# A change to a kernel

A Trainium2 kernel in raw Bass. Each change is traced through the code before it is run; then its result is given, and at the end why.

## The inputs

From the reference program:

~~~python
D_MODEL = 1024
BATCH = 1
SEQ = 128
DEPTH = 2
DEC_BATCH = 1
DEC_SEQ = 256
PAST_LEN = 128
GRID_W = 64
D_CONV = 512
CONV_K = 31
N_HEADS = 8
QK_NOPE = 64
QK_ROPE = 32
QK_DIM = QK_NOPE + QK_ROPE
V_DIM = 64
Q_LORA = 256
KV_LORA = 128
N_GROUPS = 4
EXPERTS_PER_GROUP = 4
N_EXPERTS = N_GROUPS * EXPERTS_PER_GROUP
TOP_K_IN_GROUP = 2
D_EXPERT = 256
ROPE_BASE = 10000.0
Q_BLOCK = 128
EPS = 1e-6
IN_W = 2 * D_CONV + Q_LORA + KV_LORA + QK_ROPE + 2 * D_MODEL
kernel_name = 'hybrid_conv_mla_hmoe_diffusion_step'
~~~

The reference program's inputs, by name, type and shape:

~~~text
x_prompt: float32 [1, 128, 1024]
x_sample: float32 [1, 256, 1024]
cache_ckv: float32 [1, 2, 128, 128]
cache_krope: float32 [1, 2, 128, 32]
c: float32 [1, 1024]
c_ctx: float32 [1024]
w_ada: float32 [2, 1024, 6144]
b_ada: float32 [2, 6144]
norm1: float32 [2, 1024]
w_in: float32 [2, 1024, 3488]
q_lora_norm: float32 [2, 256]
w_uq: float32 [2, 256, 768]
kv_lora_norm: float32 [2, 128]
w_ukv: float32 [2, 128, 1024]
q_norm: float32 [2, 96]
k_norm: float32 [2, 96]
w_o: float32 [2, 512, 1024]
conv_dw: float32 [2, 31, 512]
conv_dw_b: float32 [2, 512]
conv_ln_g: float32 [2, 512]
conv_ln_b: float32 [2, 512]
w_pw2: float32 [2, 512, 1024]
w_out: float32 [2, 1024, 1024]
norm2: float32 [2, 1024]
w_group: float32 [2, 1024, 4]
b_group: float32 [2, 4]
w_expert: float32 [2, 1024, 16]
b_expert: float32 [2, 16]
w1: float32 [2, 16, 1024, 256]
w3: float32 [2, 16, 1024, 256]
w2: float32 [2, 16, 256, 1024]
~~~

## The kernel

This version passes the check below. Parts that the changes do not touch are left out, as marked.

~~~python
from contextlib import ExitStack
import numpy as np
import concourse.bass as bass
from concourse import mybir
F32 = mybir.dt.float32
I32 = mybir.dt.int32
F32R = mybir.dt.float32r
ALU = mybir.AluOpType
ACT = mybir.ActivationFunctionType
AX_X = mybir.AxisListType.X
P = 128
LAYERS = 2
D = 1024
KD = D // P
CTX, LAT, PAST = 128, 256, 128
TOK = CTX + LAT
TT = TOK // P
# ... lines 18 to 30 left out
GROUPS, EPG = 4, 4
EXPERTS = GROUPS * EPG
# ... lines 33 to 37 left out
Z_W = U_W - 2 * HALF
# ... lines 39 to 41 left out
ADA_UNITS = 6 * D * KD // UNIT
ADA_FIRST = 2 * D * KD // UNIT
ADA_COLS = UNIT // KD
FIRST_STEPS = ADA_FIRST // 2
# ... lines 46 to 51 stand in the diff
def pre_stream(l):
    ada = iter([("ada", n) for n in range(ADA_FIRST, ADA_UNITS)])
    if l == 0:
        out = []
# ... lines 56 to 83 left out
PAIR = 2
# ... lines 85 to 112 left out
NR = GROUPS + EXPERTS
C_ID, C_ONE, C_TRI, C_SLOT, C_FOLD, C_ROPE, C_ORD, C_ADA = 0, 128, 256, 384, 512, 544, 544 + 64, 544 + 68
# ... lines 115 to 117 left out
QUAD = 32
QUADS = P // QUAD
# ... lines 120 to 174 left out
def pre_jobs():
    jobs = []
    def add(name, index, taker, bank=None):
        if bank is None:
            bank = add.next
            add.next = (add.next + 1) % add.banks
        jobs.append((name, index, bank, taker))
    add.next, add.banks = 1, ADA_BANK
# ... lines 183 to 216 left out
    add.next, add.banks = 0, ADA_BANK
    for c in range(KD):
        add("wo", c, "dve")
    add("srow", 0, "act")
# ... lines 221 to 230 stand in the diff
        add("hrow", c, "dve", 5 + c % 2 if c < KD - 1 else 0)
    add("rank", 0, "dve", 3)
    return jobs
JOBS = pre_jobs()
# ... lines 235 to 237 left out
TAKEN = {}
# ... lines 239 to 245 left out
def build(nc, wpre, wmoe, x0, cond, par_in, const_in, x_out, ckv_out, kr_out):
    ctx = ExitStack()
    with ctx:
# ... lines 249 to 279 left out
        rs = place("rs", Z_W, at=rs_at)
# ... lines 281 to 288 left out
        eps = place("eps", 2)
        counts = place("counts", 2 * LAYERS + 1, I32)
        rounds, before = counts[0:1, 0:LAYERS], counts[0:1, LAYERS:2 * LAYERS + 1]
# ... lines 292 to 295 left out
        XW = TOK + 2
        gates_at = region(2 * KD * TOK + 2 * KD)
        xa = v3(place("xa", KD * XW, at=gates_at + 4 * KD * TOK), KD)
        lrow = place("lrow", XW, at=gates_at)
# ... lines 300 to 366 left out
        at = [0]
# ... lines 368 to 372 left out
        lat_r = sm(6)
# ... lines 374 to 377 left out
        lg = v3(head_ss, TT)
# ... lines 379 to 396 left out
        pos = sm(TT)
# ... lines 398 to 411 left out
        ps = ctx.enter_context(nc.psum_tensor("ps", [P, 8, 512], F32))
        ident = const[:, C_ID:C_ID + P]
        ones = const[:, C_ONE:C_ONE + P]
        tri = const[:, C_TRI:C_TRI + P]
        slot_no = const[:, C_SLOT:C_SLOT + P]
        fold = const[:, C_FOLD:C_FOLD + QUAD]
# ... lines 418 to 422 left out
        route_w = pf("route_w").rearrange("p (c n) -> p c n", c=KD)
# ... lines 424 to 462 left out
        psum_full = sem("psum_full")
        taken = {"act": sem("psum_taken_by_act"), "dve": sem("psum_taken_by_dve")}
        sq_ready = sem("sq_ready")
        root_spread = sem("root_spread")
# ... lines 467 to 485 left out
        merged = sem("merged")
# ... lines 487 to 489 left out
        routed = sem("routed")
        ckv_stored = sem("ckv_stored")
        pick_ready = sem("pick_ready")
        pickT_full = sem("pickT_full")
# ... lines 494 to 525 left out
        def passes(eng, l):
            settle(eng)
            return eng.value_load(rounds[0:1, l:l + 1], min_val=1, max_val=3)
        def wait_full(eng, l, name, index=0):
            eng.wait_ge(psum_full, l * len(FULL_JOBS) + (FULL[(name, index)] + 1))
        def wait_taken(eng, l, name, index=0):
            who, n = TAKEN[(name, index)]
            eng.wait_ge(taken[who], l * N_TAKEN[who] + (n + 1))
# ... lines 534 to 539 left out
        def ps_of(name, index=0):
            return ps[:, JOBS[JOB[(name, index)]][2], :]
# ... lines 542 to 545 left out
        def make_hi(eng, l, base, use16, n):
# ... lines 547 to 551 left out
            nc.scalar.activation(w_hi[place_of(n)], slot(pre_slot(l, at)), ACT.Copy).then_inc(split_hi, 1)
# ... lines 553 to 560 left out
        def _(sp):
# ... lines 562 to 565 left out
            for l in range(LAYERS):
# ... lines 567 to 581 left out
                def experts(i, pair, layers_first=False):
                    split_base = splits_before(sp, l, i)
                    for m in range(PAIR_UNITS):
# ... lines 585 to 589 left out
                        sp.dma_start(slot(at), wmoe[l, pair, m]).then_inc(w_landed[at], 16)
# ... lines 591 to 593 left out
                sp.wait_ge(routed, l + 1)
# ... lines 595 to 608 left out
        def _(pool):
            pool.dma_start(par, par_in[0]).then_inc(par_loaded, 16)
            for l in range(LAYERS):
# ... lines 612 to 627 left out
                if l < LAYERS - 1:
                    pool.wait_ge(routed, l + 1)
                    pool.dma_start(par, par_in[l + 1]).then_inc(par_loaded, 16)
        @block.tensor
        def _(pe):
            mm = nc.tensor.matmul
# ... lines 634 to 651 left out
            def split_product(out, lhs, rhs, start=True, stop=True, await_chunk=None):
                n = len(lhs)
                for i, ((lh, ll), (rh, rl)) in enumerate(zip(lhs, rhs)):
                    if await_chunk is not None:
                        await_chunk(i)
# ... lines 657 to 680 left out
            for l in range(LAYERS):
# ... lines 682 to 684 left out
                def begin(name, index=0, source=None):
                    j = JOB[(name, index)]
                    bank = JOBS[j][2]
                    earlier = [(n, i) for n, i, b, _ in JOBS[:j] if b == bank][-1:] + ([source] if source else [])
                    last = {TAKEN[e][0]: e for e in sorted(earlier, key=lambda e: TAKEN[e][1])}
                    for e in last.values():
                        wait_taken(pe, l, *e)
                    return ps[:, bank, :]
# ... lines 693 to 722 left out
                    if n == end - 1:
                        m.then_inc(ada_full, 1)
                    held.append(raw_used)
                def square_sum():
# ... lines 727 to 742 stand in the diff
                    else:
                        wait_made(pe, base, SPLIT_AT[("lat", c // 4)])
                    n = place_of(SPLIT_AT[("lat", c // 4)])
                    a = c % 4 * LAT_W
                    w = [(w_hi[n][:, a:a + LAT_W], w_lo[n][:, a:a + LAT_W])]
                    pe.wait_ge(h_ready, l * KD + (c + 1))
                    for t in range(TT):
                        m = split_product(outs[t][:, 0:LAT_W], pairs(h_hi, h_lo, KD, t * P, (t + 1) * P)[c:c + 1],
                                          w, start=(c == 0), stop=(c == KD - 1))
                        if c == KD - 1:
                            m.then_inc(psum_full, 1)
                    if c % 4 == 3:
                        held.append(split_used)
                if l == 0:
# ... lines 757 to 761 left out
                    outs = [begin("lat", t) for t in range(TT)]
# ... lines 763 to 783 left out
                for c in range(KC):
                    w = split_unit("glu", c, KD)
                    for half, name in enumerate(("glu_a", "glu_b")):
                        out = begin(name, c)
                        split_product(out[:, 0:TOK], w(half * P, (half + 1) * P), tokens).then_inc(psum_full, 1)
# ... lines 789 to 791 left out
                    if c == LATT_AFTER:
                        for n in range(3):
                            out = begin("latT", n, source=("lat", TT - 1))
                            transposes(out, [cq[:, t, n * P:(n + 1) * P] if n < 2 else ckv[:, t, :] for t in range(TT)]
                                       ).then_inc(psum_full, 1)
# ... lines 797 to 799 left out
                for tap in range(TAPS):
                    for j in range(QUADS):
# ... lines 802 to 804 left out
                        if tap == TAPS - 1:
                            m.then_inc(psum_full, 1)
                w = raw_unit("uq", 0)
                for j in range(2 * TT):
# ... lines 809 to 811 left out
                    product(out[:, 0:n], [cqT[:, c, t * P:(t + 1) * P] for c in range(2)],
                            [w[:, c * H * QK + half * n:c * H * QK + (half + 1) * n] for c in range(2)]
                            ).then_inc(psum_full, 1)
                held.append(raw_used)
                w = raw_unit("ukv", 0)
                for t in range(KT):
                    for half, name in enumerate(("k", "v")):
                        out = begin(name, t, source=("latT", 2))
                        product(out[:, 0:512], [ckvT[:, t * P:(t + 1) * P]], [w[:, half * 512:(half + 1) * 512]]
                                ).then_inc(psum_full, 1)
                held.append(raw_used)
                out = begin("csum")
                wait_taken(pe, l, "cpart", QUADS - 1)
                for j in range(QUADS):
                    m = mm(out[QUAD * j:QUAD * (j + 1), 0:Z_W], fold, conv_parts[:, j, :], start=True, stop=True)
                m.then_inc(psum_full, 1)
                for c in range(KD):
                    w = split_unit("gate", c, KD)
                    for half in range(2):
                        out = begin("gate", 2 * c + half)
                        split_product(out[:, 0:TOK], w(half * P, (half + 1) * P), tokens).then_inc(psum_full, 1)
# ... lines 833 to 838 left out
                product(out[:, 0:Z_W], [ones] * KC, [z[:, c, :] for c in range(KC)]).then_inc(psum_full, 1)
                for n, (name, tiles) in enumerate((("qT", TT), ("kT", KT))):
                    pe.wait_ge(qk_ready, l * 2 + (n + 1))
                    for hd in range(H):
                        out = begin(name, hd)
                        transposes(out[0:QK, :], [q[:, t, hd, :] if n == 0 else k[:, t, hd, :] for t in range(tiles)]
                                   ).then_inc(psum_full, 1)
                    if n == 0:
                        out = begin("var")
                        pe.wait_ge(z_squared, l + 1)
                        product(out[:, 0:Z_W], [ones] * KC, [u[:, c, HALF:HALF + Z_W] for c in range(KC)]
                                ).then_inc(psum_full, 1)
                        ada_columns(batches_before(l, "ada") + 1)
                def scores(i):
# ... lines 853 to 856 left out
                    product(out[:, 0:n], [qT[0:QK, hd, t * P:(t + 1) * P]], [keys]).then_inc(psum_full, 1)
                def turn_probs(i):
# ... lines 859 to 865 left out
                    m.then_inc(psum_full, 1)
                def weigh(n):
# ... lines 868 to 877 left out
                    m.then_inc(psum_full if t == TT - 1 else pv_done, 1)
# ... lines 879 to 892 left out
                for c in range(4):
                    a, b = c * P, (c + 1) * P
                    split_product(ps_of("wo", c)[:, 0:TOK], [(hi[:, a:b], lo[:, a:b])], pairs(oT_hi, oT_lo, 4, 0, TOK)[3:],
                                  start=False).then_inc(psum_full, 1)
# ... lines 897 to 899 left out
                def widen(name, n, rhs, await_first=None):
                    w = split_unit(name, n, len(rhs))
                    for c in range(4):
# ... lines 903 to 905 left out
                        split_product(out[:, 0:TOK], w(c * P, (c + 1) * P), rhs).then_inc(psum_full, 1)
# ... lines 907 to 912 left out
                transposes(out, [shift_flat[:, b * P:(b + 1) * P].bitcast(F32) for b in range(2)]).then_inc(psum_full, 1)
# ... lines 914 to 916 left out
                def turn_rows(c):
                    out = begin("hrow", c)
                    pe.wait_ge(xa_ready, l * KD + (c + 1))
                    transposes(out, [xa[:, c, t * P:(t + 1) * P] for t in range(TT)]).then_inc(psum_full, 1)
                def logit_tile(c, a, stop):
                    j = c % QUADS
                    pe.wait_ge(xa_ready, l * KD + (c + 1 if a == 0 else 1))
                    n = FIELD["route_w"][0] + c * NR
                    return mm(ps_of("lrow")[QUAD * j:QUAD * (j + 1), a:XW], par[:, n:n + QUAD], xa[:, c, a:XW],
                              start=(c < QUADS), stop=stop)
                def behind_wout(c):
                    if 2 <= c < HROW_EARLY + 2:
                        turn_rows(c - 2)
                    if c == 4:
                        begin("lrow")
                        for n in range(QUADS):
                            logit_tile(n, 0, False)
                    if c == 6:
                        logit_tile(4, 0, True)
                        logit_tile(5, 0, True)
# ... lines 937 to 942 stand in the diff
                    if half == 0:
# ... lines 944 to 957 stand in the diff
                    first(mm(out[:, t:t + 1], rs[:, t * P:(t + 1) * P], ones[:, 0:1], start=(t == 0), stop=False))
                pe.wait_ge(sq_ready, l * 2 * KD + 2 * KD)
# ... lines 960 to 977 stand in the diff
                out = begin("rank")
                pe.wait_ge(onehot_ready, l + 1)
                mm(out[:, 0:(TT + 1) * GROUPS], counting[:, P:2 * P], oh_r, start=True, stop=False)
                for t in range(TT):
                    n = TT - t
                    m = mm(out[:, (t + 1) * GROUPS:(TT + 1) * GROUPS], counting[:, 0:P],
                           oh_r[:, t:t + 1, :].broadcast_to([P, n, GROUPS]), start=False, stop=(t == TT - 1))
                m.then_inc(psum_full, 1)
                assert not held
                pe.wait_ge(routed, l + 1)
                n = passes(pe, l)
# ... lines 989 to 993 left out
                def gather_weights(i):
                    n = EPG + 1
                    for b in range(PAIR):
                        m = product(ps[:, 7, FE + b * n:FE + (b + 1) * n], [pick[:, t, b * P:(b + 1) * P].bitcast(F32) for t in range(TT)],
# ... lines 998 to 1004 stand in the diff
                            first(m)
                    m.then_inc(ind_full, 1)
                def gather(i, quarter):
                    if quarter >= 2:
                        pe.wait_ge(hg_dve, i * QUARTERS + (quarter - 1))
                    for c in range(2):
                        out = ps[:, 4 + quarter % 2, c * PAIR * P:(c + 1) * PAIR * P]
                        f = 2 * quarter + c
                        for t in range(TT):
                            for part, src in enumerate((hrow_hi, hrow_lo)):
                                mm(out, src[:, t, f * P:(f + 1) * P], pick[:, t, :],
# ... lines 1016 to 1018 left out
                    for c in range(2):
                        out = ps[:, 4 + quarter % 2, c * PAIR * P:(c + 1) * PAIR * P]
                        rows = slice(QUAD * quarter, QUAD * (quarter + 1))
                        m = mm(out, srow[rows, c, :], places_sum[rows, :], start=False, stop=(c == 1))
                    m.then_inc(hg_full, 1)
                def pair_round(i, leads, last):
# ... lines 1025 to 1054 left out
                    def down(e):
# ... lines 1056 to 1058 left out
                        if e == EPG:
                            pe.wait_ge(y_dve, i * (2 * PAIR) + 2)
# ... lines 1061 to 1069 left out
                    def back(c, b):
                        if b == 1 and c in (0, KD // 2):
                            pe.wait_ge(y_dve, i * (2 * PAIR) + (2 + c // (KD // 2) + 1))
# ... lines 1073 to 1082 left out
                    for e in range(PAIR_EXPERTS):
# ... lines 1084 to 1086 left out
                        if e == 1:
                            for b in range(PAIR):
                                transposes(ps[:, 4 + b, :], [pick[:, t, b * P:(b + 1) * P].bitcast(F32) for t in range(TT)]
                                           ).then_inc(pickT_full, 1)
                        if e < PAIR_EXPERTS - 1:
                            up(e + 1, 1)
                        elif not last:
                            pe.wait_ge(pickT_taken, i * PAIR + PAIR)
# ... lines 1095 to 1102 left out
                    pe.wait_ge(pickT_taken, i * PAIR + PAIR)
# ... lines 1104 to 1107 left out
                    for c in range(BACK_EARLY, KD):
# ... lines 1109 to 1114 left out
                        if c == KD // 2:
                            pe.wait_ge(y_dve, i * (2 * PAIR) + 2 * PAIR)
# ... lines 1117 to 1119 left out
                with pe.Fori(0, n) as p:
# ... lines 1121 to 1125 left out
                    for pair in range(PAIRS):
                        pair_round(pe.snap(i0 + pair) if pair else i0, pair == 0, pair == PAIRS - 1)
        @block.scalar
        def _(act):
            af = nc.scalar.activation
            count = [0]
            def chain(ins):
                count[0] += 1
                ins.then_inc(act_order, 1)
                act.wait_ge(act_order, count[0])
            def rewind():
                if count[0]:
                    act.sem_clear(act_order)
                    count[0] = 0
            act.wait_ge(loaded, 32)
            af(cond_sb[:, :, :], cond_sb[:, :, :], ACT.Silu).then_inc(cond_ready, 1)
            act.wait_ge(set_up, 1)
            for l in range(LAYERS):
# ... lines 1144 to 1154 stand in the diff
                    for c in range(KD):
# ... lines 1156 to 1162 stand in the diff
                        if l > 0 and c == 0 or l == 0 and c % 2 == 0:
                            act.wait_ge(layer_set, c // 2 + 1 if l == 0 else FIRST_STEPS + l)
                        act.wait_ge(xn_ready, l * KD + (c + 1))
                        for st, (a, b) in enumerate(((0, CTX), (CTX, TOK))):
                            m = af(h_hi[:, c, a:b], h[:, c, a:b], ACT.Identity, bias=mod[:, c, st:st + 1], scale=1.0)
# ... lines 1168 to 1172 left out
                for t in range(TT):
                    wait_full(act, l, "lat", t)
                    src = ps_of("lat", t)
# ... lines 1176 to 1178 left out
                chain(af(unused[:, TT * LAT_W:TT * LAT_W + ROPE], pf("cache_kr"), ACT.Square, accum_out=kr_ss[:, TT:TT + 1]))
                af(lat_r[:, 0:3], lat_ss[:, 0:3], ACT.Sqrt, bias=eps[:, 0:1], scale=1.0 / QL)
                af(lat_r[:, 3:6], lat_ss[:, 3:6], ACT.Sqrt, bias=eps[:, 0:1], scale=1.0 / KVL).then_inc(lat_rms, 1)
                hi(3)
                hi(4)
                for c in range(KC):
# ... lines 1185 to 1187 left out
                    af(sig[:, c % 2, :], ps_of("glu_b", c)[:, 0:TOK], ACT.Sigmoid).then_inc(taken["act"], 1)
                    if c < KC - 1:
                        hi(5 + c)
                for j in range(QUADS):
                    wait_full(act, l, "cpart", j)
                    af(conv_parts[:, j, :], ps_of("cpart", j)[:, 0:Z_W], ACT.Copy).then_inc(taken["act"], 1)
                n_sq = 0
                for j in range(2 * TT):
# ... lines 1196 to 1203 left out
                    af(q[:, t, half * 4:half * 4 + 4, :], src.rearrange("p (h d) -> p h d", h=4), ACT.Copy
                       ).then_inc(taken["act"], 1)
                    n_sq += 1
                for t in range(KT):
# ... lines 1208 to 1211 left out
                    af(k[:, t, :, 0:NOPE], src.rearrange("p (h d) -> p h d", h=H), ACT.Copy).then_inc(taken["act"], 1)
                    n_sq += 1
                    wait_full(act, l, "v", t)
                    af(v[:, t, :], ps_of("v", t), ACT.Copy).then_inc(taken["act"], 1)
                wait_full(act, l, "csum")
                af(z[:, 0, :], ps_of("csum")[:, 0:Z_W], ACT.Identity, bias=pf("dw_b")[:, 0:1]).then_inc(taken["act"], 1)
                act.wait_ge(head_summed, l + 1)
                af(head_r[:, 0:24], head_ss[:, 0:24], ACT.Sqrt, bias=eps[:, 1:2], scale=1.0)
                af(head_r[:, 24:56], head_ss[:, 24:56], ACT.Sqrt, bias=eps[:, 0:1], scale=1.0 / QK).then_inc(head_rooted, 1)
                for c in range(2 * KD):
                    wait_full(act, l, "gate", c)
                    af(gates[:, c, :], ps_of("gate", c)[:, 0:TOK], ACT.Sigmoid).then_inc(taken["act"], 1)
                    if c % 2 and 8 + c // 2 < EARLY_SPLITS:
                        hi(8 + c // 2)
                for hd in range(H):
                    wait_full(act, l, "qT", hd)
                    af(qT[0:QK, hd, :], ps_of("qT", hd)[0:QK, 0:TOK], ACT.Copy).then_inc(taken["act"], 1)
# ... lines 1229 to 1232 left out
                af(rs[:, :], ps_of("var")[:, 0:Z_W], ACT.Sqrt, bias=eps[:, 0:1], scale=1.0 / DC).then_inc(taken["act"], 1)
                for hd in range(H):
                    wait_full(act, l, "kT", hd)
                    af(kT[0:QK, hd, :], ps_of("kT", hd)[0:QK, :], ACT.Copy).then_inc(taken["act"], 1)
                def soft(i):
# ... lines 1238 to 1242 left out
                    af(probs[i % PROBS][:, 0:n], ps_of("s", i)[:, 0:n], ACT.Exp, bias=row_max[:, i:i + 1],
                       accum_out=row_sum[:, i:i + 1]).then_inc(taken["act"], 1)
                def copy_pT(i):
# ... lines 1246 to 1249 left out
                    af(probsT[:, i % TURNED, 0:n], ps_of("pT", i)[:, 0:n], ACT.Copy).then_inc(taken["act"], 1)
                def oT_top(p):
                    wait_full(act, l, "oT", p)
                    af(oT_hi[:, p, :], ps_of("oT", p)[:, 0:TOK], ACT.Copy).then_inc(oT_hi_done, 1)
# ... lines 1254 to 1267 left out
                for c in range(KC):
                    m = af(z[:, c, :], z[:, c, :], ACT.Silu, scale=pf("ln_g")[:, c:c + 1], bias=pf("ln_b")[:, c:c + 1])
                chain(m)
                for c in range(KC):
                    af(cT_hi[:, c, 0:CTX], z[:, c, 0:CTX], ACT.Copy)
                    af(cT_hi[:, c, CTX:TOK], z[:, c, Z_LAT:Z_W], ACT.Copy).then_inc(cT_hi_done, 1)
# ... lines 1274 to 1277 left out
                af(srow, v3(ps_of("srow")[:, 0:2 * P], 2), ACT.Copy).then_inc(taken["act"], 1)
                for c in range(KD):
                    act.wait_ge(sum_raw, l * KD + (c + 1))
                    af(h_hi[:, c, :], gates[:, c, :], ACT.Copy).then_inc(sum_hi_done, 1)
# ... lines 1282 to 1284 left out
                    hi(n)
                def rows_top(c):
                    wait_full(act, l, "hrow", c)
                    af(hrow_hi[:, :, c * P:(c + 1) * P], v3(ps_of("hrow", c)[:, 0:TOK], TT), ACT.Copy).then_inc(hrow_hi_done, 1)
# ... lines 1289 to 1302 stand in the diff
                    rows_top(c)
                act.wait_ge(routed, l + 1)
                n = passes(act, l)
                rewind()
                settle(act)
                def gathered(i, quarter):
                    act.wait_ge(hg_full, i * QUARTERS + (quarter + 1))
                    af(hg_hi[:, 2 * quarter:2 * quarter + 2, :], v3(ps[:, 4 + quarter % 2, :], 2), ACT.Copy
                       ).then_inc(hg_hi_done, 1)
                def sums_placed(i):
                    act.wait_ge(ind_full, i + 1)
                    af(places_sum, ps[:, 3, 0:PAIR * P], ACT.Copy).then_inc(ind_taken, 1)
                def make_hi_of(i):
                    mbase = act.snap(splits_before(act, l, i) + PRE_SPLITS)
                    m16 = act.snap(landed16(act, i))
                    def hi(m):
                        act.wait_ge(w_landed[moe_slot(l, m)], m16 + turns_in(l, PRE_UNITS[l] + m))
                        act.wait_ge(split_used, mbase + (m - MOE_PLACES + 1))
                        af(w_hi[m % MOE_PLACES], slot(moe_slot(l, m)), ACT.Copy).then_inc(split_hi, 1)
                    return hi
                def pair_round(i, last):
# ... lines 1324 to 1326 left out
                    def places(_):
                        for b in range(PAIR):
                            act.wait_ge(pickT_full, i * PAIR + (b + 1))
                            af(pickT[b], ps[:, 4 + b, 0:TOK], ACT.Copy).then_inc(pickT_taken, 1)
# ... lines 1331 to 1337 left out
                    def hT(e):
# ... lines 1339 to 1341 left out
                        af(hT_hi[:, e % 2, :, :], v3(ps[:, 6 + e % 2, 0:FE], 2), ACT.Copy).then_inc(hT_hi_done, 1)
                    def total(n):
                        b, half = divmod(n, 2)
                        act.wait_ge(w2_done, ex0 + (b + 1) * EPG)
                        af(y_hi[b][:, half * 512:(half + 1) * 512], ps[:, half, :], ACT.Copy).then_inc(y_hi_done, 1)
# ... lines 1347 to 1369 left out
        def _(dve):
            vt = nc.vector.tensor_tensor
            vs = nc.vector.tensor_scalar
# ... lines 1373 to 1379 left out
            def chain(ins):
                mark(ins)
                dve.wait_ge(dve_order, count[0])
            def rewind():
                dve.wait_ge(dve_order, count[0])
                dve.sem_clear(dve_order)
                count[0] = 0
# ... lines 1387 to 1404 left out
            def first_finish(b):
# ... lines 1406 to 1408 left out
                bias = const[:, C_ADA:C_ADA + 2 * ADA_FIRST].rearrange("p (k b c) -> p b c k", k=2, c=2)[:, b]
                vt(out, src, bias.unsqueeze(3).broadcast_to([P, 2, 2, 2]), ALU.add).then_inc(adaT_taken, 1)
            dve.sem_inc(split_lo, 1)
            dve.sem_inc(x_moe, KD)
            for l in range(LAYERS):
                done = rounds_before(dve, l)
                base = splits_before(dve, l, done)
                def add_squares(c):
                    dve.wait_ge(sq_ready, l * 2 * KD + (KD + c + 1))
                    m = vt(rs[:, 0:TOK], h[:, 0, :] if c == 1 else rs[:, 0:TOK], h[:, c, :], ALU.add)
                    if c == KD - 2:
                        m.then_inc(sums_ready, 1)
                    else:
                        chain(m)
                dve.wait_ge(par_loaded, l * 16 + 16)
                def gain(which, name, a=0, b=KD):
                    return stt(amp[:, which, a:b, :], mod[:, 24 * which + 8 + a:24 * which + 8 + b, :], 1.0,
                               pf(name)[:, a:b].unsqueeze(2).broadcast_to([P, b - a, 2]), ALU.add, ALU.mult)
# ... lines 1427 to 1434 left out
                def lat_part(a, b):
                    dve.wait_ge(split_hi, base + 1)
                    return lower(w_lo[place_of(0)][:, a:b], slot(pre_slot(l, PRE_AT[l][SPLIT[0]]))[:, a:b],
# ... lines 1438 to 1447 stand in the diff
                else:
                    dve.wait_ge(adaT_taken, batches_before(l, "ada"))
                    gain(0, "norm1").then_inc(layer_set, 1)
                    root()
                    lat_part(0, 2 * LAT_W).then_inc(lat_begun, 1)
                def norm(below):
                    wait_full(dve, l, "spread")
                    for c in range(KD):
                        for st, (a, b) in enumerate(((0, CTX), (CTX, TOK))):
                            m = stt(h[:, c, a:b], x[:, c, a:b], amp[:, 0, c, st:st + 1], ps_of("spread")[:, a:b],
# ... lines 1458 to 1475 left out
                def below(c):
                    dve.wait_ge(h_hi_done, l * KD + (c + 1))
                    for st, (a, b) in enumerate(((0, CTX), (CTX, TOK))):
                        m = stt(h_lo[:, c, a:b], h[:, c, a:b], mod[:, c, st:st + 1],
                                h_hi[:, c, a:b].bitcast(F32), ALU.add, ALU.subtract)
                        if c == KD - 1 and st == 0:
                            m.then_inc(taken["dve"], 1)
# ... lines 1483 to 1489 left out
                for t in range(TT):
# ... lines 1491 to 1493 left out
                    copy(kr[:, t, :], src[:, QL + KVL:QL + KVL + ROPE]).then_inc(taken["dve"], 1)
# ... lines 1495 to 1518 left out
                for c in range(KC):
# ... lines 1520 to 1523 left out
                    vt(u[:, c, U_LAT:U_LAT + LAT], src[:, CTX:TOK], sig[:, c % 2, CTX:TOK], ALU.mult
                       ).then_inc(taken["dve"], 1)
                    if c == LATT_AFTER:
                        mark(copy(ckvT[:, TOK:KEYS], pf("cache_ckv")))
                        for n in range(3):
# ... lines 1529 to 1531 left out
                            vs(dst, ps_of("latT", n)[:, 0:TOK], part, None, ALU.mult).then_inc(taken["dve"], 1)
# ... lines 1533 to 1567 left out
                vt(hs4, hs4, kr_ss.unsqueeze(2).broadcast_to([P, KT, H]), ALU.add).then_inc(head_summed, 1)
# ... lines 1569 to 1604 left out
                m.then_inc(taken["dve"], 1)
# ... lines 1606 to 1620 left out
                def copy_pT(i):
# ... lines 1622 to 1625 left out
                    copy(probsT[:, i % TURNED, 0:n], ps_of("pT", i)[:, 0:n]).then_inc(taken["dve"], 1)
                def invert(i):
                    wait_taken(dve, l, "s", i)
                    nc.vector.reciprocal(row_sum[:, i:i + 1], row_sum[:, i:i + 1]).then_inc(sums_inverted, 1)
                def oT_rest(p):
                    dve.wait_ge(oT_hi_done, l * 4 + (p + 1))
                    lower(oT_lo[:, p, :], ps_of("oT", p)[:, 0:TOK], oT_hi[:, p, :]).then_inc(taken["dve"], 1)
# ... lines 1633 to 1667 left out
                for c in range(KD):
                    wait_full(dve, l, "wo", c)
                    vt(gates[:, KD + c, :], gates[:, KD + c, :], ps_of("wo", c)[:, 0:TOK], ALU.mult
                       ).then_inc(taken["dve"], 1)
                    if c % 4 == 3:
                        lo(next(splits))
                def finish_sum(c):
                    dve.wait_ge(sum_hi_done, l * KD + (c + 1))
                    lower(h_lo[:, c, :], gates[:, c, :], h_hi[:, c, :]).then_inc(merged, 1)
                for c in range(KD):
                    wait_full(dve, l, "pw2", c)
                    vt(gates[:, c, :], gates[:, c, :], ps_of("pw2", c)[:, 0:TOK], ALU.mult).then_inc(taken["dve"], 1)
# ... lines 1680 to 1687 left out
                def rows_rest(c):
                    dve.wait_ge(hrow_hi_done, l * KD + (c + 1))
                    lower(hrow_lo[:, :, c * P:(c + 1) * P], v3(ps_of("hrow", c)[:, 0:TOK], TT),
                          hrow_hi[:, :, c * P:(c + 1) * P]).then_inc(taken["dve"], 1)
                dve.wait_ge(gain2_ready, l + 1)
                mark(copy(xa[:, :, TOK:XW], shift2))
                for c in range(KD):
# ... lines 1695 to 1707 left out
                    m.then_inc(taken["dve"], 1)
# ... lines 1709 to 1717 left out
                wait_taken(dve, l, "ss", 1)
# ... lines 1719 to 1736 left out
                wait_full(dve, l, "lg")
                src = ps_of("lg")[:, 0:(TT + 2) * NR].rearrange("p (t n) -> p t n", n=NR)
                chain(vt(lshift, src[:, TT:TT + 2, :], pf("route_b").unsqueeze(1).broadcast_to([P, 2, NR]), ALU.add))
                for t in range(TT):
                    m = stt(lg[:, t, :], src[:, t, :], inv[:, t:t + 1], lshift[:, min(t, 1), :], ALU.mult, ALU.add)
                m.then_inc(taken["dve"], 1)
                wait_taken(dve, l, "lg")
                g_lg = lg[:, :, 0:GROUPS]
                chain(nc.vector.tensor_reduce(best, g_lg, AX_X, ALU.max))
# ... lines 1746 to 1750 left out
                rank = ps_of("rank")[:, 0:(TT + 1) * 4].rearrange("p (t n) -> p t n", n=4)
                mark(vt(tie, rank[:, 0:TT, :], oh_g, ALU.mult))
                nc.vector.tensor_reduce(most[:, 0:1], rank[:, TT, :], AX_X, ALU.max).then_inc(taken["dve"], 1)
                dve.wait_ge(dve_order, count[0])
                mark(nc.vector.tensor_reduce(pos, tie, AX_X, ALU.add))
                wait_taken(dve, l, "rank")
                chain(vs(most[:, 1:2], most[:, 0:1], float(P), 1.0, ALU.is_gt, ALU.add))
                chain(stt(most[:, 2:3], most[:, 0:1], float(2 * P), most[:, 1:2], ALU.is_gt, ALU.add))
# ... lines 1759 to 1773 stand in the diff
                        own = tmp16[:, t * 16:(t + 1) * 16].rearrange("p (e g) -> p e g", e=EPG)
                        mark(vt(own, lg[:, t, GROUPS:NR].rearrange("p (g e) -> p e g", g=GROUPS),
                                oh_g[:, t, :].unsqueeze(1).broadcast_to([P, EPG, GROUPS]), ALU.mult))
                    dve.wait_ge(dve_order, count[0])
                    chain(nc.vector.tensor_reduce(e_own.rearrange("p t e -> p (t e)"),
                                                  tmp16.rearrange("p (n g) -> p n g", g=GROUPS), AX_X, ALU.add))
                    chain(nc.vector.tensor_reduce(m1, e_own, AX_X, ALU.max))
                    chain(one_hot(oh_1, e_own, m1))
                    chain(stt(e_rest, oh_1, -3.0e38, e_own, ALU.mult, ALU.add))
                    chain(nc.vector.tensor_reduce(m2, e_rest, AX_X, ALU.max))
                    vt(ex[:, :, 4], m2, m1, ALU.subtract).then_inc(ex_in, PAIRS)
                def weigh_experts(i0):
                    chain(one_hot(oh_2, e_rest, m2))
                    dve.wait_ge(ex_out, dve.snap(i0 + PAIRS))
                    mark(nc.vector.tensor_reduce(gw, exo[:, :, 0:4], AX_X, ALU.add))
                    chain(vs(dn, exo[:, :, 4], 1.0, None, ALU.add))
                    chain(vt(dn, dn, gw, ALU.mult))
                    chain(nc.vector.reciprocal(v1, dn))
                    chain(vt(v1, v1, inv, ALU.mult))
                    chain(vt(v2, v1, exo[:, :, 4], ALU.mult))
# ... lines 1794 to 1796 left out
                def weighed(i):
                    dve.wait_ge(cwg_full, i + 1)
                    copy(cwg, ps[:, 7, FE:FE + PAIR * (EPG + 1)].rearrange("p (b n) -> p b n", b=PAIR)).then_inc(cwg_taken, 1)
# ... lines 1800 to 1809 left out
                def pair_round(i, pair, last):
# ... lines 1811 to 1819 left out
                        stt(hm[:, e % 2, :], hs[:, e % 2, :], cwg[:, e // EPG, e % EPG:e % EPG + 1], ps[:, 2 + e % 2, FE:2 * FE],
                            ALU.mult, ALU.mult).then_inc(hm_ready, 1)
                    def hT(e):
                        dve.wait_ge(hT_hi_done, ex0 + (e + 1))
# ... lines 1824 to 1832 stand in the diff
                        lo512, hi512 = half * 512, (half + 1) * 512
                        lower(y_lo[b][:, lo512:hi512], ps[:, half, :], y_hi[b][:, lo512:hi512]).then_inc(y_dve, 1)
                    for kind, n in pair_steps(last):
# ... lines 1836 to 1841 left out
                    for c, bank in enumerate(BACK_BANKS):
                        dve.wait_ge(back_full, i * KD + (c + 1))
                        for st, (a, b) in enumerate(((0, CTX), (CTX, TOK))):
                            m = stt(x[:, c, a:b], ps[:, bank, a:b], mod[:, 40 + c, st:st + 1], x[:, c, a:b],
                                    ALU.mult, ALU.add)
                        m.then_inc(x_moe, 1)
# ... lines 1848 to 1854 stand in the diff
                    gathered(i0, 1)
                    choose(i0)
                    lo(1)
                    gathered(i0, 2)
                    gathered(i0, 3)
                    weigh_experts(i0)
                    lo(2)
# ... lines 1862 to 1869 stand in the diff
def _unit(a):
    out = np.zeros((P, UNIT), np.float32)
    out[:, :a.shape[1]] = a
# ... lines 1873 to 1893 left out
def _params(w, l):
    row = lambda a: np.broadcast_to(a.reshape(1, -1), (P, a.size))
# ... lines 1896 to 1943 left out
~~~

## The check

Each version is built for the chip and then run in the instruction-level simulator with its race detector on. The run must end, and the outputs must be finite and agree with the reference within bounds. A version can fail by a data race, a semaphore race, a deadlock, NaN or inf, wrong values, a read of memory that it has not written, or a refusal by the build. The simulator fills memory that was never written with NaN and refuses most reads of bytes that still belong to an earlier tile.

## Change 1, to the kernel above

~~~diff
--- before.py
+++ after.py
@@ -46,6 +46,7 @@
 GATE_ADAS = [(1, 2, 2, 2, 2, 2, 1, 1), (1,) * KD]
 ADA_AHEAD = 3
 ADA_BANK = 7
+QTOK = TOK // 4
 COND_AT = 32 - 2
 LAT_ADA = 3
 NEXT_WOUT = (1, 1, 2, 0)
@@ -221,10 +222,11 @@
     for c in range(KD):
         add("pw2", c, "dve")
     for c in range(KD):
+        if c == KD - 1:
+            add("lrow", 0, "act", 2)
         add("wout", c, "dve", c % 2)
         if 2 <= c < HROW_EARLY + 2:
             add("hrow", c - 2, "dve", 5 + c % 2)
-    add("lrow", 0, "act", 2)
     add("ss", 1, "act", 3)
     add("lg", 0, "dve", 4)
     for c in range(HROW_EARLY, KD):
@@ -727,16 +729,19 @@
                     out = begin("ss", 0)
                     for c in range(KD):
                         pe.wait_ge(sq_ready, l * 2 * KD + (c + 1))
-                        for t in range(TT):
-                            m = mm(out[:, t:t + 1], h[:, c, t * P:(t + 1) * P], ones[:, 0:1],
-                                   start=(c + t == 0), stop=(c == KD - 1 and t == TT - 1))
-                            if c + t == 0:
+                        for j in range(QUADS):
+                            m = mm(out[QUAD * j:QUAD * (j + 1), 0:QTOK], ones[:, 0:QUAD],
+                                   h[:, c, j * QTOK:(j + 1) * QTOK], start=(c == 0), stop=(c == KD - 1))
+                            if c + j == 0:
                                 first(m)
                     m.then_inc(psum_full, 1)
                 def spread_root():
                     out = begin("spread")
                     pe.wait_ge(root_spread, l + 1)
-                    mm(out[:, 0:TOK], ones, rs[:, 0:TOK], start=True, stop=True).then_inc(psum_full, 1)
+                    for j in range(QUADS):
+                        row = ident[:, QUAD * j:QUAD * j + 1].broadcast_to([P, P])
+                        m = mm(out[:, j * QTOK:(j + 1) * QTOK], row, rs[:, 0:QTOK], start=(j == 0), stop=(j == QUADS - 1))
+                    m.then_inc(psum_full, 1)
                 def latent(c, outs):
                     if l > 0 and c < 2:
                         pe.wait_ge(lat_begun, l)
@@ -937,6 +942,21 @@
                         logit_tile(7, TOK, True)
                         if l < LAYERS - 1:
                             ada_columns(batches_before(l, "next") + 1)
+                def sum_merged(i):
+                    pe.wait_ge(merged, l * KD + (i + 1))
+                def last_row(i):
+                    if i == KD - 1:
+                        logit_tile(6, 0, True).then_inc(psum_full, 1)
+                def fold_rows():
+                    out = begin("lg")
+                    wait_taken(pe, l, "lrow")
+                    for t in range(TT):
+                        mm(out[:, t * NR:(t + 1) * NR], lrow[:, t * P:(t + 1) * P], fold[:, 0:NR],
+                           start=(t == 0), stop=False)
+                    for st in range(2):
+                        n = (TT + st) * NR
+                        mm(out[:, n:n + NR], lrow[:, TOK + st:TOK + st + 1].broadcast_to([P, P]), fold[:, 0:NR],
+                           start=False, stop=False)
                 tokens = pairs(h_hi, h_lo, KD, 0, TOK)
                 for c in range(KD):
                     n, half = divmod(c, 2)
@@ -944,14 +964,13 @@
                         w = split_unit("wout", n, KD)
                     out = begin("wout", c)
                     split_product(out[:, 0:TOK], w(half * P, (half + 1) * P), tokens,
-                                  await_chunk=(lambda i: pe.wait_ge(merged, l * KD + (i + 1))) if c == 0 else None
-                                  ).then_inc(psum_full, 1)
+                                  await_chunk={0: sum_merged, KD - 1: last_row}.get(c)).then_inc(psum_full, 1)
                     if half == 1:
                         held.append(split_used)
                         for e in adas_after(l, "wout", n):
                             ada(e)
                     behind_wout(c)
-                logit_tile(6, 0, True).then_inc(psum_full, 1)
+                fold_rows()
                 out = begin("ss", 1)
                 pe.wait_ge(sums_ready, l + 1)
                 for t in range(TT):
@@ -960,18 +979,11 @@
                 for t in range(TT):
                     m = mm(out[:, t:t + 1], h[:, KD - 1, t * P:(t + 1) * P], ones[:, 0:1], start=False, stop=(t == TT - 1))
                 m.then_inc(psum_full, 1)
-                out = begin("lg")
+                out = ps_of("lg")
                 pe.wait_ge(xa_ready, l * KD + KD)
                 for t in range(TT):
-                    mm(out[:, t * NR:(t + 1) * NR], xa[:, KD - 1, t * P:(t + 1) * P], route_w[:, KD - 1, :],
-                       start=(t == 0), stop=False)
-                wait_taken(pe, l, "lrow")
-                for t in range(TT):
-                    mm(out[:, t * NR:(t + 1) * NR], lrow[:, t * P:(t + 1) * P], fold[:, 0:NR], start=False, stop=False)
-                for st in range(2):
-                    n = (TT + st) * NR
-                    m = mm(out[:, n:n + NR], lrow[:, TOK + st:TOK + st + 1].broadcast_to([P, P]), fold[:, 0:NR],
-                           start=False, stop=(st == 1))
+                    m = mm(out[:, t * NR:(t + 1) * NR], xa[:, KD - 1, t * P:(t + 1) * P], route_w[:, KD - 1, :],
+                           start=False, stop=(t == TT - 1))
                 m.then_inc(psum_full, 1)
                 for c in range(HROW_EARLY, KD):
                     turn_rows(c)
@@ -998,7 +1010,7 @@
                                     [cwr[:, t, :] for t in range(TT)])
                     m.then_inc(cwg_full, 1)
                 def place_sums(i):
-                    pe.wait_ge(pick_ready, i * PAIR + PAIR)
+                    pe.wait_ge(pick_ready, i * PAIR + (l + 1) * PAIR)
                     for t in range(TT):
                         m = mm(ps[:, 3, 0:PAIR * P], rms_rows[:, t, :], pick[:, t, :], start=(t == 0), stop=(t == TT - 1))
                         if t == 0:
@@ -1144,11 +1156,11 @@
                 done = rounds_before(act, l)
                 base = splits_before(act, l, done)
                 base16 = landed16(act, done)
+                af(lat_r[:, 0:1], eps[:, 0:1], ACT.Sqrt)
                 act.wait_ge(x_loaded, 16)
                 def hi(n):
                     make_hi(act, l, base, base16, n)
                 def norm():
-                    af(lat_r[:, 0:1], eps[:, 0:1], ACT.Sqrt)
                     if l > 0:
                         act.wait_ge(split_used, base)
                         hi(0)
@@ -1156,7 +1168,7 @@
                         act.wait_ge(x_moe, done * KD + (c + 1))
                         af(h[:, c, :], x[:, c, :], ACT.Square).then_inc(sq_ready, 1)
                     wait_full(act, l, "ss", 0)
-                    af(lat_r[:, 0:TT], ps_of("ss", 0)[:, 0:TT], ACT.Sqrt, bias=eps[:, 0:1],
+                    af(rs[:, 0:QTOK], ps_of("ss", 0)[:, 0:QTOK], ACT.Sqrt, bias=eps[:, 0:1],
                        scale=1.0 / D).then_inc(taken["act"], 1)
                     hi(1 if l > 0 else 0)
                     for c in range(KD):
@@ -1289,14 +1301,15 @@
                 for c in range(KD):
                     if 3 <= c < HROW_EARLY + 3:
                         rows_top(c - 3)
+                    if c == KD - 1:
+                        wait_full(act, l, "lrow")
+                        af(lrow, ps_of("lrow")[:, 0:XW], ACT.Copy).then_inc(taken["act"], 1)
                     wait_taken(act, l, "wout", c)
                     if c == KD - 1:
                         af(rms[:, 0:1], eps[:, 0:1], ACT.Sqrt)
                     af(h[:, c, :], x[:, c, :], ACT.Square).then_inc(sq_ready, 1)
                     if c == KD - 2:
                         af(counting, const[:, C_ONE:C_ONE + 2 * P], ACT.Copy)
-                wait_full(act, l, "lrow")
-                af(lrow, ps_of("lrow")[:, 0:XW], ACT.Copy).then_inc(taken["act"], 1)
                 wait_full(act, l, "ss", 1)
                 af(rms, ps_of("ss", 1)[:, 0:TT], ACT.Sqrt, bias=eps[:, 0:1], scale=1.0 / D).then_inc(taken["act"], 1)
                 for c in range(HROW_EARLY, KD):
@@ -1438,10 +1451,7 @@
                                  w_hi[place_of(0)][:, a:b])
                 def root():
                     wait_taken(dve, l, "ss", 0)
-                    chain(nc.vector.reciprocal(lat_r[:, 0:TT], lat_r[:, 0:TT]))
-                    for t in range(TT):
-                        m = vs(rs[:, t * P:(t + 1) * P], ident, lat_r[:, t:t + 1], None, ALU.mult)
-                    m.then_inc(root_spread, 1)
+                    nc.vector.reciprocal(rs[:, 0:QTOK], rs[:, 0:QTOK]).then_inc(root_spread, 1)
                 if l == 0:
                     root()
                     first_gain(0)
@@ -1759,15 +1769,16 @@
                 mark(copy(rounds[0:1, l:l + 1], most[0:1, 2:3]))
                 chain(stt(low[0:1, 0:1], most[0:1, 2:3], float(PAIRS), prev[0:1, :], ALU.mult, ALU.add))
                 copy(before[0:1, l + 1:l + 2], low[0:1, 0:1]).then_inc(routed, 1)
-                dve.wait_ge(routed, l + 1)
-                n = passes(dve, l)
-                rewind()
                 def make_pick(g):
                     for b in range(PAIR):
                         for t in range(TT):
                             m = vs(pick[:, t, b * P:(b + 1) * P], slot_no, pos[:, t:t + 1], oh_g[:, t, g + b:g + b + 1],
                                    ALU.is_equal, ALU.mult)
                         m.then_inc(pick_ready, 1)
+                make_pick(0)
+                dve.wait_ge(routed, l + 1)
+                n = passes(dve, l)
+                rewind()
                 def choose(i0):
                     mark(vt(ex[:, :, 0:4], g_lg, b4(best), ALU.subtract))
                     for t in range(TT):
@@ -1824,9 +1835,12 @@
                         lower(hT_lo[e % 2], v3(ps[:, 6 + e % 2, 0:FE], 2), hT_hi[:, e % 2, :, :]
                               ).then_inc(hT_taken, 1)
                     def places(_):
-                        if not last:
-                            dve.wait_ge(pickT_full, i * PAIR + PAIR)
-                            make_pick((pair + 1) * PAIR)
+                        dve.wait_ge(pickT_full, i * PAIR + PAIR)
+                        if last:
+                            chain(vs(pos, pos, -float(P), None, ALU.add))
+                        make_pick(0 if last else (pair + 1) * PAIR)
+                        if last:
+                            rewind()
                     def total(n):
                         b, half = divmod(n, 2)
                         dve.wait_ge(y_hi_done, i * (2 * PAIR) + (n + 1))
@@ -1848,7 +1862,6 @@
                     dve.wait_ge(x_moe, i * KD + 2 * KD)
                 with dve.Fori(0, n) as p:
                     i0 = dve.snap(done + p * PAIRS)
-                    make_pick(0)
                     lo = make_lo_of(i0)
                     lo(0)
                     gathered(i0, 0)
@@ -1862,8 +1875,6 @@
                     weighed(i0)
                     for pair in range(PAIRS):
                         pair_round(dve.snap(i0 + pair) if pair else i0, pair, pair == PAIRS - 1)
-                    chain(vs(pos, pos, -float(P), None, ALU.add))
-                    rewind()
 def _fold(w, cols):
     kk, n = w.shape
     return w.reshape(kk // P, P, n // cols, cols).transpose(2, 1, 0, 3).reshape(n // cols, P, kk // P * cols)
~~~

### Trace

1. Hunks in order.
   - `QTOK = 96` is added.
   - JOBS: `lrow` (bank 2, act) moves ahead of `wout` 7.
   - `square_sum` writes four quadrants of the `ss` bank, 96 columns each. `spread_root` becomes four matmuls from `ident` columns and `rs[:, 0:96]`.
   - PE: `last_row` puts the closing `lrow` tile inside `wout` 7, `fold_rows` opens `lg` (bank 4) before `ss` 1, and the `xa` chunk-7 products close it.
   - `place_sums` waits for `i * PAIR + (l + 1) * PAIR` on `pick_ready`.
   - ACT: the dummy Sqrt moves up, the root goes to `rs`, and the `lrow` copy moves to c = 7.
   - DVE: `root` is one reciprocal. The first `make_pick(0)` goes before the loop, and the later ones, the `pos` step and `rewind` go into `places`.

2. Norm sum. `out[QUAD*j:QUAD*(j+1), 0:QTOK]`, with `ones[:, 0:QUAD]` stationary and `h[:, c, 96j:96j+96]` moving, gives 32 equal rows per token group, over tokens 0–95, 96–191, 192–287 and 288–383. The output starts at 0, 32, 64 and 96, all legal column tiles with M = 32. `start=(c == 0)` is set in each of the four groups. Does one start erase another group? The Trainium skill's PSUM page states that the clearing covers the bank times the quadrants written, so the groups are independent. Eight chunks accumulate, and one increment comes on the last matmul, since TensorE completes matmuls in program order.

3. Root. ACT reads all 128 rows by 96 columns, every one written in step 2, into `rs[:, 0:96]`, and increments `taken["act"]`. DVE `root` has `wait_taken(dve, l, "ss", 0)`, then inverts in place and increments `root_spread` once per layer, as the removed code did. PE waits `root_spread, l + 1`. No unwritten column of `rs` is read, because all the new reads stop at 96.

4. Does ACT's write to `rs` come too early, now that another engine does it? In layer 1 it follows `wait_full "ss" 0`, which needs all eight squares. The squares need `x_moe` at done*8+8, the last DVE updates of the MoE. The earlier readers of `rs` on DVE and PE (`ss` 1, the variance use) come before those. `rs_at` and its neighbours are left out, so aliasing cannot be examined further.

5. Spread. The stationary `ident[:, 32j:32j+1].broadcast_to([P, P])` has a one only in partition 32j, so column block j receives `rs[32j, :]` on every partition. That covers columns 0–95, 96–191, 192–287 and 288–383. Only j = 0 has start. It clears the bits of the whole bank on all quadrants, so j = 1..3 find clear bits and overwrite. A zero-step stationary already appears with `lrow`. The zeros meet only finite values. The value is the same 1/rms as before.

6. Order of `psum_full`. By hand the jobs now run: `wout` 6, any `hrow` 4, `lrow`, `wout` 7. PE at c = 6 runs the product, then `behind_wout(6)`: a possible `turn_rows(4)`, then tiles 4, 5 and 7 (the last only on columns TOK onward). At c = 7, `last_row` acts at i = 7: `logit_tile(6, 0, True).then_inc(psum_full, 1)` is issued before the last products of `wout` 7. The increments therefore match the list. At c = 0 the dictionary yields `sum_merged`, for c = 1..6 it yields None, so the merge wait survives.

7. Does `last_row` deadlock? Tile 6 needs `xa_ready` at l*8+7, which DVE raises after `wout` 6, and `wout` 6 was complete before. ACT at c = 7 waits for `lrow` before square 7. That square needs `wout` 7 taken anyway, and DVE's chunk 6 cannot need it. `rows_top(4)`, if present, waits on an `hrow` issued before. DVE lines 1695–1707 are left out; in the printed lines the chain is acyclic.

8. Banks: `wout` 7 is in bank 1 and `lrow` in bank 2, so interleaving is harmless. In `lrow`, quadrant 2 gets chunks 2 and 6, and quadrant 3 gets chunk 3 plus the two shift columns of 7. The taken order on act is still `lrow` before `ss` 1, and ACT issues them so.

9. The ACT write of `lrow` overlays the first 386 columns of `gates`, that is, chunk 0 and two columns of chunk 1. Could a reader remain? DVE's `finish_sum` reads them and increments `merged`. PE waits all eight merges in `wout` 0, and ACT waits for the later `lrow` count. That closes the chain for these reads, without the moved-away `wout` 7 wait.

10. `lg`. `fold_rows` calls `begin("lg")`, which waits for bank 4's earlier taker, and `wait_taken(pe, l, "lrow")`. Start on t = 0 with M = 128 clears bits everywhere. Columns 20–99 are overwritten as they come: t = 1, 2 and both shift rows. The later `xa` products add on set bits in columns 0–59. No other start hits bank 4, because `ss` 1 is in bank 3. The increment comes at the last product, after that of `ss` 1, matching JOBS. The `xa_ready` wait at l*8+8 is kept.

11. `pick_ready` counts, PAIRS = 2, each `make_pick` adding 2. Layer 0 pair 0: 2 made, waits 0+2. Pair 1: 4 made after pair 0's `places`, waits 4. The second pass's pair 0 (i = 2): 6, waits 6. With n passes, layer 0 ends at 4n+2. Layer 1's opening pick gives 4n+4, and pair i = 2n waits 4n+4. Exact, so the wait cannot pass on a leftover pick. Whether other waits on `pick_ready` exist in lines 1025–1054 is not shown.

12. Overwriting `pick`: `places` now waits `pickT_full` at i*2+2 on every pair. PE raises it with transposes on every pair, last included. TensorE completes in order, so the earlier gathers of that pick are finished. In layer 1 the opening pick follows DVE's wait for `rank`, behind all MoE matmuls of layer 0.

13. Inputs of the moved `make_pick(0)`: `pos` comes from a marked reduce. The `chain` calls after it wait on the `dve_order` count that includes it, so `pos` has landed. `oh_g` was waited on earlier. Nothing from the `routed` or `passes` waits feeds the pick.

14. The `pos` step: `chain` waits before `make_pick(0)` reads the new value. `rewind` then waits for the full count and clears. Do marks follow the clear in the same trip? The printed steps after it (the `hm` product, `hT`, `total`, the x update) raise only `hm_ready`, `hT_taken`, `y_dve` and `x_moe`; lines 1811–1819 and 1836–1841 are left out. Count and semaphore both return to zero for the back edge on those lines.

15. Dummy Sqrt: `eps` is ready through `set_up`, and `lat_r` is written again before any use. Its readers in the previous layer lie far behind the `routed` wait.

16. Weighing. No printed line yields a fault. The riskiest new access is DVE rewriting `pick` in the last pair for the next pass; `dve.wait_ge(pickT_full, i * PAIR + PAIR)` and the shifted `(l + 1) * PAIR` wait close it. What remains open is aliasing of `rs` and unseen uses of `pick_ready` or `dve_order`. The forecast is a pass.

Verdict before the run: it passes the check (chance of passing: 80 in 100).

### Result

The version passed the check. It also gave the right result on a Trainium2 chip.

## Why change 1 passed

A near version failed with a data race:

~~~text
PsumBankConflict: PSUM bank conflict (core 0): PE WRITE(ps) and the earlier PE WRITE(ps) both use PSUM bank 2, partitions 0-31, and nothing orders them: the earlier instruction is PE instruction #41 and engine PE is only synchronized with PE instructions through #32. PSUM collision: two Tensor Engine matmuls from different row tiles (stationary operands at SBUF partitions 0 and 32, tiling mode 32x128) write the same PSUM bank quadrant (partitions 0-127 and 0-127) without ordering. The PE array runs different row tiles of one tiling mode concurrently; on trn2 this is NRT error 1004 (PSUM_COLLISION) at 4 or more fp32 columns per matmul and silently wrong sums at 1-2 columns.
[cut]
~~~

From that version to this one:

~~~diff
--- before.py
+++ after.py
@@ -740,6 +740,6 @@
                     pe.wait_ge(root_spread, l + 1)
                     for j in range(QUADS):
-                        row = slice(QUAD * j, QUAD * j + 1)
-                        m = mm(out[:, j * QTOK:(j + 1) * QTOK], ones[row, :], rs[row, 0:QTOK], start=(j == 0), stop=(j == QUADS - 1))
+                        row = ident[:, QUAD * j:QUAD * j + 1].broadcast_to([P, P])
+                        m = mm(out[:, j * QTOK:(j + 1) * QTOK], row, rs[:, 0:QTOK], start=(j == 0), stop=(j == QUADS - 1))
                     m.then_inc(psum_full, 1)
                 def latent(c, outs):
~~~

The easiest place to break is `spread_root`: four matmuls write all 128 partitions of one PSUM bank, in column blocks of 96, with no wait between them.

The near version took each row alone: `ones[row, :]` against `rs[row, 0:QTOK]`, with `row` starting at partition 0, 32, 64 or 96. One-row operands at different starts fall in different row tiles. The message names exactly that: stationary operands at partitions 0 and 32, tiling mode 32x128, both writing bank 2, PE synchronized only through #32 while the earlier write is #41. The pair is likely j = 0 and j = 1; the message does not name the source lines, and the bank of `spread` is in a left-out line.

The passing line uses `ident[:, QUAD * j:QUAD * j + 1].broadcast_to([P, P])` with `rs[:, 0:QTOK]`. Each matmul now contracts over all 128 partitions, so there are no different row tiles. The single one in partition 32j still selects `rs[32j, :]`, and j = 0's start leaves clear bits for the other column blocks.

The deciding rule, from the message and the Trainium skill's PSUM page: matmuls of different row tiles of one tiling mode must not write one bank quadrant unordered. The four `square_sum` outputs sit in different quadrants and also contract over all 128 rows.

The trace in hindsight. The forecast was right. Step 5 decided the most: it traced the one in partition 32j, the four blocks of 96 columns and the clear bits after j = 0. It did not ask which row tiles the operands occupy, the risk that the near version ran into; the full-partition slices it quoted imply the answer. The count in step 11 holds: layer 0 ends at 4n + 2, the opening pick makes 4n + 4, and i = 2n waits for 4n + 4. Steps 4, 7, 9, 11, 12 and 14 lean on left-out lines (the place of `rs`, the `xa` loop, the place of `gates`, the value of PAIRS and other `pick_ready` waits, the `rank` wait, remaining marks). The simulator pass shows no reported fault there, and the chip run gave the right result.

To carry over. When a change splits one matmul into several that write the same PSUM bank and partitions, check the start partition and row count of each stationary operand: short operands in different row tiles of one tiling mode collide unless ordered, while a selection by a one-hot column over all 128 rows does not.
